# A change to a kernel

A Trainium2 kernel in Tile. Each change is traced through the code before it is run; then its result is given, and at the end why.

## The inputs

From the reference program:

~~~python
D_MODEL = 1024
BATCH = 1
SEQ = 256
DEPTH = 1
GLA_HEADS = 4
GLA_DK = D_MODEL // 2
GLA_DV = D_MODEL
GLA_DKH = GLA_DK // GLA_HEADS
GLA_DVH = GLA_DV // GLA_HEADS
GATE_RANK = 16
GATE_TAU = 16.0
CHUNK = 64
CONV_DIM = D_MODEL
CONV_WIDTH = 3
IN_SIZES = (GLA_DK, GLA_DK, GLA_DV, GATE_RANK, GLA_DV, CONV_DIM, CONV_DIM, CONV_DIM, D_MODEL, D_MODEL)
IN_COLS = sum(IN_SIZES)
IN_SPLITS = tuple(int(s) for s in np.cumsum(IN_SIZES)[:-1])
N_GROUPS = 8
EXPERTS_PER_GROUP = 8
N_EXPERTS = N_GROUPS * EXPERTS_PER_GROUP
TOP_K = 2
D_EXPERT = D_MODEL // 2
MOE_BLOCK = 256
EPS = 1e-6
kernel_name = "hybrid_gla_shortconv_hiermoe_adaln"
_drawn_inputs = setup_inputs
def setup_inputs(seed: int = 0) -> dict:
    key = jax.random.key(seed)
    ks = jax.random.split(key, 24)
    D, L = D_MODEL, DEPTH
    def nrm(k, shape, scale):
        return jax.random.normal(k, shape, jnp.float32) * scale
    return {
        "x": nrm(ks[0], (BATCH, SEQ, D), 1.0),
        "c": nrm(ks[1], (BATCH, D), 1.0),
        "mod_w": nrm(ks[2], (L, D, 6 * D), 0.5 * D ** -0.5),
        "mod_b": nrm(ks[3], (L, 6 * D), 0.02),
        "norm1_g": 1.0 + nrm(ks[4], (L, D), 0.02),
        "w_in": nrm(ks[5], (L, D, IN_COLS), D ** -0.5),
        "gate_w2": nrm(ks[6], (L, GATE_RANK, GLA_DK), GATE_RANK ** -0.5),
        "gate_b": nrm(ks[7], (L, GLA_DK), 0.1),
        "gla_norm_g": 1.0 + nrm(ks[8], (L, GLA_DV), 0.02),
        "conv_w": nrm(ks[9], (L, CONV_WIDTH, CONV_DIM), CONV_WIDTH ** -0.5),
        "w_gla_out": nrm(ks[10], (L, GLA_DV, D), GLA_DV ** -0.5),
        "w_conv_out": nrm(ks[11], (L, CONV_DIM, D), CONV_DIM ** -0.5),
        "w_out": nrm(ks[12], (L, D, D), D ** -0.5),
        "norm2_g": 1.0 + nrm(ks[13], (L, D), 0.02),
        "router_group_w": nrm(ks[14], (L, D, N_GROUPS), D ** -0.5),
        "router_group_b": nrm(ks[15], (L, N_GROUPS), 0.01),
        "router_expert_w": nrm(ks[16], (L, D, N_EXPERTS), D ** -0.5),
        "router_expert_b": nrm(ks[17], (L, N_EXPERTS), 0.01),
        "expert_w1": nrm(ks[18], (L, N_EXPERTS, D, D_EXPERT), D ** -0.5),
        "expert_w3": nrm(ks[19], (L, N_EXPERTS, D, D_EXPERT), D ** -0.5),
        "expert_w2": nrm(ks[20], (L, N_EXPERTS, D_EXPERT, D), D_EXPERT ** -0.5),
        "final_norm_g": 1.0 + nrm(ks[21], (D,), 0.02),
    }
def setup_inputs(seed=0):
    import zlib
    import numpy as np
    out = dict(_drawn_inputs(seed))
    spreads = {}
    factors = {'norm1_g': 5.977,
     'gate_w2': 3.72,
     'gate_b': 8.0,
     'gla_norm_g': 64.0,
     'norm2_g': 24.999,
     'router_group_b': 64.0,
     'router_expert_b': 64.0,
     'final_norm_g': 7.704}
    for name, (base, spread) in spreads.items():
        noise = np.random.default_rng([zlib.crc32(name.encode()), seed]).standard_normal(out[name].shape)
        drawn = base * np.exp(spread * noise) if base else spread * noise
        out[name] = __import__('jax').numpy.asarray(drawn.astype(out[name].dtype))
    for name, factor in factors.items():
        out[name] = (out[name] * factor).astype(out[name].dtype)
    return out
~~~

## The kernel

This version passes the check below. Parts that the changes do not touch are left out, as marked.

~~~python
from contextlib import ExitStack
import concourse.bass as bass
import concourse.tile as tile
from concourse import mybir
from concourse._compat import with_exitstack
F32 = mybir.dt.float32
F32R = mybir.dt.float32r
BF = mybir.dt.bfloat16
I32 = mybir.dt.int32
U32 = mybir.dt.uint32
AF = mybir.ActivationFunctionType
OP = mybir.AluOpType
AX = mybir.AxisListType
D = 1024
KT = 8
TOK = 256
TT = 2
H = 4
NE = 64
CAP = 32
EPG = 4
NGRP = NE // EPG
NU = 12
NOV = 15
# ... lines 25 to 30 stand in the diff
LA = 5
SPLIT = ("T6", "T7", "T3")
EPS = 1e-6
CB, CN1, CN2, CGG, CCW, CGB, NCOL = 0, 48, 56, 64, 72, 96, 100
class Stream:
    def __init__(self, nc, pool, ring, blocks, units):
        self.nc, self.pool, self.ring, self.blocks, self.units = nc, pool, ring, blocks, units
        self.nb, self.at, self.last = 0, {}, {}
        self.tiles, self.tags, self.n = {}, {}, 0
    def bfree(self, i):
        if self.nb < len(self.blocks):
            key, src = self.blocks[self.nb]
            self.nb += 1
# ... lines 44 to 61 left out
    def free(self, tag):
        if self.n == len(self.units):
            return
        key, pieces = self.units[self.n]
        self.n += 1
        t = self.slot(tag)
        self.tiles[key], self.tags[key] = t, tag
        for dst, src in pieces:
            self.nc.sync.dma_start(dst(t), src)
    def done(self, key, keep=False):
        tag = self.tags.pop(key)
        del self.tiles[key]
        if not keep:
            self.free(tag)
        return tag
@with_exitstack
def trunk_kernel(ctx: ExitStack, tc: tile.TileContext, xT: bass.AP, c: bass.AP, modw: bass.AP,
                 cols: bass.AP, win: bass.AP, wgd: bass.AP, gw2: bass.AP, wr: bass.AP,
                 rb: bass.AP, fg: bass.AP, ew: bass.AP, out: bass.AP):
    nc = tc.nc
    V, S, T, G = nc.vector, nc.scalar, nc.tensor, nc.gpsimd
    sm = ctx.enter_context(tc.tile_pool(name="sm", bufs=1))
    big = ctx.enter_context(tc.tile_pool(name="big", bufs=1))
    pm = ctx.enter_context(tc.tile_pool(name="pm", bufs=1, space=bass.MemoryType.PSUM))
    pz_cm = tc.tile_pool(name="pz", bufs=1, space=bass.MemoryType.PSUM)
    pz = pz_cm.__enter__()
    ctx.enter_context(tc.manual_schedule())
    rot = {"m": 0, "z": 0}
    mring = [0, 1, 2, 3]
    def mt(*shape):
        i = mring[rot["m"] % len(mring)]
        rot["m"] += 1
        return pm.tile([128, *(shape or (512,))], F32, name="m", tag=f"M{i}")
    def zt(*shape):
        i = rot["z"] % 4
        rot["z"] += 1
        return pz.tile([128, *(shape or (2, TOK))], F32, name="z", tag=f"Z{i}")
    def bcast_rows(ap, n):
# ... lines 100 to 112 stand in the diff
    for n, b in enumerate(MODS):
        mod_at.setdefault(b, []).append((4 + n // 4, n % 4))
    blocks = []
# ... lines 116 to 123 stand in the diff
        for m, i in mod_at.get(j - LA, ()):
            blocks.append((("m", m, i), modw[m, :, 1024 * i:1024 * i + 1024]))
    units = []
    last = NGRP - 1
    for g in range(NGRP):
        for u in range(NU):
            if g < last or u < KT:
                units.append((("e", g, u), [(lambda t: t, ew[g, u])]))
                continue
            c0, cw, fs = LASTW[u - KT]
            pieces = []
            for n, f in enumerate(fs):
                src = ew[g, KT + f].rearrange("p (j d) -> p j d", j=EPG)[:, :, c0:c0 + cw]
                pieces.append((lambda t, n=n, w=EPG * cw: t[:, n * w:n * w + w].rearrange("p (j d) -> p j d", j=EPG),
                               src))
            units.append((("e", g, u), pieces))
    ring = big.tile([128, NB, 1024], F32, name="ring", tag="R")
    st = Stream(nc, big, ring, blocks, units)
    def unit(*u):
        return st.tiles[u].rearrange("p (b k) -> p b k", b=4)
    xt = big.tile([128, 4, 1024], F32, name="xt", tag="T5")
    cB, scr = xt[:, 2], xt[:, 3]
# ... lines 146 to 154 stand in the diff
    wgt = e11[:, 1024:1280].rearrange("p (k r) -> p k r", k=KT)
    gw2t = e11[:, 1536:2048]
    gdt = e11[:, 2048:2304]
    jp = e11[:, 2304:2432].bitcast(I32)
    gt2 = sm.tile([128, 1024], F32, name="gt")
    wrt = gt2[:, 0:576].rearrange("p (k e) -> p k e", k=KT)
    rbt = gt2[:, 576:648]
# ... lines 162 to 169 stand in the diff
    ident = sm.tile([128, 128], F32, name="ident")
    V.tensor_scalar(ident, jp, 0.0, None, op0=OP.is_equal)
    cmask = sm.tile([128, 128], I32, name="cmask")
    V.tensor_scalar(cmask, jp, 0.0, None, op0=OP.is_ge)
# ... lines 174 to 181 stand in the diff
    G.iota(iog, pattern=[[128, NGRP + 4]], base=0, channel_multiplier=0,
           allow_small_or_imprecise_dtypes=True)
    G.memset(smask, 1.0)
    G.memset(smask.rearrange("p (c t) -> p c t", t=64)[:, :, 0:1], 0.0)
    P1 = sm.tile([128, 2, TT, 128], F32, name="P1")
    G.memset(P1, 0.0)
    for h in range(H):
        G.memset(P1[32 * h:32 * h + 1, h // 2, h % 2], 1.0)
    scr2 = sm.tile([128, 256], F32, name="scr2")
    modc = sm.tile([128, 48], F32, name="modc")
    dum = sm.tile([128, 1], F32, name="dum")
    def mod_blk(i, b):
        V.scalar_tensor_tensor(scr, st.block("m", i, b), 1.0, cB, op0=OP.mult, op1=OP.mult,
                               accum_out=modc[:, 4 * i + b:4 * i + b + 1])
        st.bdone("m", i, b)
    def mod_add(i):
        s = slice(4 * i, 4 * i + 4)
        V.tensor_add(modc[:, s], modc[:, s], colt[:, CB + 4 * i:CB + 4 * i + 4])
    t8 = big.tile([128, 2, 2048], F32, name="t8", tag="T8")
    xnt, hf = (t8[:, i].rearrange("p (k t) -> p k t", k=KT) for i in range(2))
    A1 = sm.tile([128, KT], F32, name="A1")
    hhl = big.tile([128, 2, KT, TOK], F32R, name="hhl", tag="T4")
    hl = (hhl[:, 0], hhl[:, 1])
# ... lines 205 to 211 stand in the diff
            mod_blk(2 * i, b)
            mod_blk(2 * i + 1, b)
        S.activation(A1[:, k:k + 1], modc[:, 8 * i + b:8 * i + b + 1], AF.Identity,
                     scale=colt[:, CN1 + k:CN1 + k + 1], bias=b1[:, k:k + 1])
        sh = modc[:, 8 * i + 4 + b:8 * i + 5 + b]
        S.activation(sh, sh, AF.Identity, bias=colt[:, CB + 8 * i + 4 + b:CB + 8 * i + 5 + b])
        S.activation(hf[:, k], xnt[:, k], AF.Identity, scale=A1[:, k:k + 1], bias=sh)
        S.copy(hl[0][:, k], hf[:, k])
    def h_lo(k):
        V.tensor_sub(hl[1][:, k], hf[:, k], hl[0][:, k].bitcast(F32))
    for i in range(2):
        ps = mt()
        T.matmul(ps, onesf[0:1, :], crow[:, 512 * i:512 * i + 512], start=True, stop=True)
        S.activation(cB[:, 512 * i:512 * i + 512], ps, AF.Silu)
# ... lines 226 to 251 stand in the diff
        return p % 3 if p <= XS else (p - XS - 1) % 2
    def sp(b):
        return spt[sp_slot(b)][:, b % 2]
    def split_h(b):
        if b >= len(items):
            return
        kind, n, i = items[b]
        S.copy(sp(b)[:, 0], st.block("w", n, i))
    def split_l(b):
        if b >= len(items):
            return
        kind, n, i = items[b]
        t = sp(b)
        V.tensor_sub(t[:, 1], st.block("w", n, i), t[:, 0].bitcast(F32))
        st.bdone("w", n, i)
    PASSES = ((0, 0), (0, 1), (1, 0))
    def mm_blk(b, ps, rhs, k0=0, k1=KT, clear=True):
        t = sp(b).rearrange("p s (k m) -> p s k m", k=KT)
        for k in range(k0, k1):
# ... lines 271 to 284 stand in the diff
            for n, (ws, rs) in enumerate(PASSES):
                for hh in range(2):
                    T.matmul(pv[tt][hh], hl[rs][:, kk, 128 * tt:128 * tt + 128],
                             t[:, ws, 512 * hh:512 * hh + 512],
# ... lines 289 to 304 stand in the diff
    def late_loads():
        S.dma_start(wrt, wr)
        S.dma_start(rbt, bcast_rows(rb, 72))
    L = {}
    t9 = big.tile([128, 4, 1024], F32, name="t9", tag="T9")
    gb = big.tile([128, 4, H, TOK], F32, name="gb", tag="T10")
    la, bb, eb, enb = (t9[:, i].rearrange("p (h t) -> p h t", h=H) for i in range(4))
    L["sr"], L["osq"] = (t9[:, 2 * i:2 * i + 2].rearrange("p a (k t) -> p (a k) t", t=TOK) for i in range(2))
    L["v"] = t8[:, 0].rearrange("p (t d) -> p t d", t=2)
    L["o"] = hf
    ekb, qt, kt_, ks = (gb[:, i] for i in range(4))
    decay = sm.tile([128, H, 4], F32, name="decay")
    b4 = bb.rearrange("p h (c t) -> p (h c) t", t=64)
    def gate0():
        ps = zt(512)
        for k in range(KT):
            j = k % 4
            T.matmul(ps[32 * j:32 * j + 32, :TOK], wgt[:, k], hf[:, k], start=(k < 4), stop=(k >= 4))
        L["pg"] = ps
    def gate0b():
        S.copy(gdt, L["pg"][:, :TOK])
    def gate1(i):
        ps = zt()
        for j in range(2):
            h = 2 * i + j
            T.matmul(ps[:, j], gw2t[:, 128 * h:128 * h + 128], gdt, start=True, stop=True)
        L["pg", i] = ps
    def gate_abs():
        for h in range(H):
            S.activation(bb[:, h], L["pg", h // 2][:, h % 2], AF.Abs, bias=colt[:, CGB + h:CGB + h + 1])
    def gate_min():
        for h in range(H):
            S.activation(la[:, h], L["pg", h // 2][:, h % 2], AF.Relu, bias=ngb[:, h:h + 1], scale=-1.0)
    def gate2():
        S.activation(bb, bb, AF.Exp, scale=-1.0)
    def gate3():
        S.activation(bb, bb, AF.Ln, bias=onec)
    def gate4():
        V.tensor_add(la, la, bb)
        V.tensor_tensor_scan(fl(bb), smask, fl(la), 0.0, op0=OP.mult, op1=OP.add)
    def gate5():
        S.activation(eb, bb, AF.Exp, scale=-1.0 / 16)
    def gate6():
        V.tensor_sub(ekb.rearrange("p h (c t) -> p (h c) t", t=64),
                     b4[:, :, 63:64].to_broadcast([128, 16, 64]), b4)
    def gate7():
        V.tensor_copy(decay, eb.rearrange("p h (c t) -> p h c t", t=64)[:, :, :, 63])
    def gate8():
        S.activation(enb, bb, AF.Exp, scale=1.0 / 16)
        S.activation(ekb, ekb, AF.Exp, scale=-1.0 / 16)
    def gla_setup():
        g2 = big.tile([128, 4, 1024], F32, name="gc", tag="T11")
        L["kst"] = g2[:, 0].rearrange("p (t d) -> p t d", t=2)
        L["at"] = g2[:, 1].rearrange("p (t h i) -> p t h i", t=2, h=H)
        for ch, i in ((1, 2), (2, 3), (3, 0)):
            L["S", ch] = g2[:, i].rearrange("p (h d) -> p h d", h=H)
        G.memset(g2[:, 1], 0.0)
    def gla_kst():
        L["pk"] = []
        for tt in range(TT):
            ps = mt(H, 128)
            for h in range(H):
                T.transpose(ps[:, h], ks[:, h, 128 * tt:128 * tt + 128], ident)
            L["pk"].append(ps)
    def gla_kst2():
        for tt in range(TT):
            S.copy(L["kst"][:, tt], fl(L["pk"][tt]))
    def gla_attn():
        L["pa"] = []
        for tt in range(TT):
            s = slice(128 * tt, 128 * tt + 128)
            ps = mt(H, 128)
            for h in range(H):
                T.matmul(ps[:, h], kt_[:, h, s], qt[:, h, s], start=True, stop=True)
            L["pa"].append(ps)
    def gla_attn2(tt):
        V.copy_predicated(L["at"][:, tt], cmask[:, None, :].to_broadcast([128, H, 128]), L["pa"][tt])
    def gla_state(*chs):
        for ch in chs:
            L["ps", ch] = [mt(2, 256) for _ in range(2)]
        for h in range(H):
            for ch in chs:
                tt, r = ch // 2, slice(64 * (ch % 2), 64 * (ch % 2) + 64)
                T.matmul(L["ps", ch][h // 2][:, h % 2], L["kst"][r, tt, 128 * h:128 * h + 128],
                         L["v"][r, tt, 256 * h:256 * h + 256], start=True, stop=True)
    def gla_state2(ch):
        new = L["S", ch + 1]
        for h in range(H):
            if ch == 0:
                S.copy(new[:, h], L["ps", ch][h // 2][:, h % 2])
            else:
                V.scalar_tensor_tensor(new[:, h], L["S", ch][:, h], decay[:, h, ch:ch + 1],
                                       L["ps", ch][h // 2][:, h % 2], op0=OP.mult, op1=OP.add)
    def gla_o(h):
        ps = mt(2, TOK)
        vt = L["v"]
        for a in range(2):
            f = 256 * h + 128 * a
            for tt in range(TT):
                s = slice(128 * tt, 128 * tt + 128)
                T.matmul(ps[:, a, s], vt[:, tt, f:f + 128], L["at"][:, tt, h],
                         start=(a == 0 and tt == 0), stop=False, skip_group_check=True)
            for ch in range(1, 4):
                s = slice(64 * ch, 64 * ch + 64)
                T.matmul(ps[:, a, s], L["S", ch][:, h, 128 * a:128 * a + 128], qt[:, h, s],
                         start=False, stop=(a == 1 and ch == 3), skip_group_check=True)
        L["po", h] = ps
    def gla_o2(h):
        S.copy(L["o"][:, 2 * h:2 * h + 2], L["po", h])
        S.activation(L["osq"][:, 2 * h:2 * h + 2], L["po", h], AF.Square)
    def gla_ss():
        ps = mt()
        for a in range(2):
            for h in range(H):
                T.matmul(ps[32 * h:32 * h + 32, :TOK], onesf[:, :32], L["osq"][:, 2 * h + a],
                         start=(a == 0), stop=(a == 1))
        L["pr"] = ps
    def gla_ss2():
        S.activation(scr2, L["pr"][:, :TOK], AF.Sqrt, bias=epsc, scale=1.0 / 256)
    def gla_ss3():
        V.reciprocal(scr2, scr2)
    def gla_ss4():
        L["rso"] = []
        for h in range(H):
            if h % 2 == 0:
                L["rso"].append(mt(2, TOK))
            T.matmul(L["rso"][h // 2][:, h % 2], P1[:, h // 2, h % 2], scr2, start=True, stop=True)
    def o_norm(h):
        oT = L["o"]
        o = oT[:, 2 * h:2 * h + 2]
        V.tensor_mul(o, o, L["rso"][h // 2][:, h % 2:h % 2 + 1].to_broadcast([128, 2, TOK]))
        for k in (2 * h, 2 * h + 1):
            V.scalar_tensor_tensor(oT[:, k], oT[:, k], colt[:, CGG + k:CGG + k + 1], L["sr"][:, k],
                                   op0=OP.mult, op1=OP.mult)
    def put_h(dst, x, s):
        S.copy(dst[:, 0, s], x)
    def put_l(dst, x, s):
# ... lines 442 to 455 stand in the diff
                                       t[:, d:], op0=OP.mult, op1=OP.add)
    todo = {}
    def at(i, f, *a):
        todo.setdefault(i, []).append((f, a))
    def first(i, f, *a):
# ... lines 461 to 512 stand in the diff
            if i == 3:
                at(b, mod_add, m)
    A2 = sm.tile([128, KT], F32, name="A2")
    B2 = modc[:, 24:32]
    rconst = sm.tile([128, 72], F32, name="rconst")
    ssq = sm.tile([128, TT, 5], F32, name="ssq")
    r8 = xt[:, 2:4].rearrange("p a b -> p (a b)")
    def pre_router():
        V.scalar_tensor_tensor(A2, modc[:, 32:40], 1.0, colt[:, CN2:CN2 + 8], op0=OP.add, op1=OP.mult)
        ps = mt()
        for k in range(KT):
            T.matmul(ps[:, :72], B2[:, k:k + 1].to_broadcast([128, 128]), wrt[:, k],
                     start=(k == 0), stop=(k == KT - 1))
        V.tensor_add(rconst, ps[:, :72], rbt)
        V.tensor_mul(wrt, wrt, A2[:, :, None].to_broadcast([128, KT, 72]))
        S.activation(dum, epsc, AF.Sqrt)
    at(74, pre_router)
    def x1_out(k, ps):
        V.scalar_tensor_tensor(xres[:, k], ps, modc[:, 16 + k:17 + k], xres[:, k], op0=OP.mult, op1=OP.add)
    def x1_logits(k, pt):
        for tt in range(TT):
            s = slice(128 * tt, 128 * tt + 128)
            T.transpose(pt(tt), xres[:, k, s], ident)
            T.matmul(L["pl"][:, tt, :72], xres[:, k, s], wrt[:, k], start=(k == 0 and tt == 0),
                     stop=(k == 7), skip_group_check=True)
    def x1_stats(q):
        pt = mt(TT, 2, 128)
        for j in range(2):
            x1_logits(2 * q + j, lambda tt: pt[:, tt, j])
        for tt in range(TT):
            S.activation(scr2, fl(pt[:, tt]), AF.Square, accum_out=ssq[:, tt, q:q + 1])
        acc4 = L["acc"].rearrange("p t (q d) -> p t q d", q=4)
        S.copy(acc4[:, :, q], pt.rearrange("p t j d -> p t (j d)"))
    def x1_stat(k):
        pt = [mt(128) for _ in range(TT)]
        x1_logits(k, lambda tt: pt[tt])
        c = slice(128 * k, 128 * k + 128)
        V.tensor_copy(L["acc"][:, 1, c], pt[1])
        S.activation(scr2[:, 0:128], pt[0], AF.Square, accum_out=ssq[:, 0, k - 3:k - 2])
        V.scalar_tensor_tensor(scr2[:, 128:256], L["acc"][:, 1, c], 1.0, L["acc"][:, 1, c], op0=OP.mult, op1=OP.mult,
                               accum_out=ssq[:, 1, k - 3:k - 2])
        S.copy(L["acc"][:, 0, c], pt[0])
# ... lines 555 to 564 stand in the diff
                                   op0=OP.mult, op1=OP.mult)
    def k_evac(j):
        s = slice(2 * j, 2 * j + 2)
        V.tensor_mul(ks[:, s], pk[j], ekb[:, s])
        V.tensor_mul(kt_[:, s], pk[j], enb[:, s])
# ... lines 570 to 585 stand in the diff
                (V.tensor_copy if tt else S.copy)(L["v"][:, tt, 512 * hh:512 * hh + 512], pv[tt][hh])
# ... lines 587 to 593 stand in the diff
            at(b + 1, x1_stat, 4 + i)
            return
        half = int(n[1:])
        q = 2 * half + i // 2
        s = slice(2 * q, 2 * q + 2)
        if i % 2 == 0:
            return
# ... lines 601 to 611 stand in the diff
            pre(b + 4, b_evac, q, ps)
            at(b + 5, b_high, q)
            at(b + 6, b_low, q)
        elif kind in "ag":
            if kind == "a" and q == 0:
                L["sg"] = big.tile([128, 2, KT, TOK], F32, name="sg", tag="T8")
            S.activation(L["sg"][:, 0 if kind == "a" else 1, s], ps, AF.Sigmoid)
# ... lines 619 to 625 stand in the diff
            y, t = L["sg"][:, 0, s], L["sg"][:, 1, s]
            V.tensor_mul(t, t, ps)
            V.tensor_add(y, y, t)
            put_h(L["yhl"], y, s)
            if q < 3:
                at(b + 1, put_l, L["yhl"], y, s)
            else:
                put_l(L["yhl"], y, s)
                at(b, st.free, "T9")
                at(b + 2, o_setup)
        elif kind == "O":
# ... lines 637 to 639 left out
    def o_setup():
        wk = big.tile([128, 2, TT, D], F32, name="wk", tag="T8")
        L["acc"], L["h2"] = wk[:, 0], wk[:, 1]
        L["pl"] = mt(2, 128)
        mring.remove((rot["m"] - 1) % 4)
        rot["m"] = 0
    def run(b):
        for f, a in todo.pop(b, []):
            f(*a)
    pend = None
    nb = len(items)
    for b in range(LA):
# ... lines 652 to 669 stand in the diff
            evac(b, *pend)
        run((b, "pre"))
# ... lines 672 to 681 stand in the diff
            if n == "O0" and i == 0:
                mm_blk(b, ps[:, 0], rhs, 0, 6)
                mm_blk(b + 1, ps[:, 1], rhs, 0, 6, clear=False)
                mm_blk(b, ps[:, 0], rhs, 6, 8)
            elif n == "O0" and i == 1:
                mm_blk(b, ps[:, 1], rhs, 6, 8)
            elif n == "O1" and i >= 2:
# ... lines 689 to 691 left out
        pend = (kind, n, i, ps)
        if b % 2 and all(sp_slot(a) != sp_slot(b) for a in range(b + 1, nb)):
            st.free(SPLIT[sp_slot(b)])
    st.free("T4")
    evac(nb, *pend)
    run(nb)
    run(nb + 1)
    acc, h2 = L["acc"], L["h2"]
    assert not todo
    rs = sm.tile([128, 4], F32, name="rs")
    pl = L["pl"]
    V.tensor_reduce(rs[:, 2:4], ssq, axis=AX.X, op=OP.add)
    S.activation(rs[:, 0:2], rs[:, 2:4], AF.Sqrt, bias=epsc, scale=1.0 / D)
    V.reciprocal(rs[:, 0:2], rs[:, 0:2])
# ... lines 706 to 729 left out
    osum = sm.tile([128, 2, 64], BF, name="osum")
    def keep_warm(n):
        for _ in range(n):
            T.matmul(warm, ident, xres[:, 0:2].rearrange("p k t -> p (k t)"), start=True, stop=True)
    warm = zt(512)
    rank = sm.tile([128, 2, 2], F32, name="rank")
    dst = sm.tile([128, 2, 2], F32, name="dst")
    dov = sm.tile([128, 2, 2], F32, name="dov")
    wt = sm.tile([128, 2, 2], F32, name="wt")
    dg = sm.tile([128, 4, NGRP], F32, name="dg")
    dgo = sm.tile([128, 4, 4], F32, name="dgo")
    ebi = sm.tile([128, 3, 16], I32, name="ebi")
    for tt in range(TT):
        V.scalar_tensor_tensor(lg[:, tt], pl[:, tt, :72], rs[:, tt:tt + 1], rconst, op0=OP.mult, op1=OP.add)
    for tt in range(TT):
        V.max(gm[:, tt], lg[:, tt, :8])
    for tt in range(TT):
        V.max_index(gi[:, tt], gm[:, tt], lg[:, tt, :8])
    for tt in range(TT):
        S.activation(h2[:, tt], acc[:, tt], AF.Copy, scale=rs[:, tt:tt + 1])
    V.tensor_tensor(off8, io[:, None, :8].to_broadcast([128, 2, 8]), gi[:, :, 0:1].to_broadcast([128, 2, 8]),
                    op=OP.not_equal)
    V.scalar_tensor_tensor(lm.rearrange("p t (g e) -> p t g e", g=8), off8[:, :, :, None].to_broadcast([128, 2, 8, 8]),
                           -3.0e38, lg[:, :, 8:72].rearrange("p t (g e) -> p t g e", g=8), op0=OP.mult, op1=OP.add)
    for tt in range(TT):
        V.max(em[:, tt], lm[:, tt])
    for tt in range(TT):
        V.max_index(ei[:, tt], em[:, tt], lm[:, tt])
    V.tensor_tensor(OO, io[:, None, None, :64].to_broadcast([128, 2, 2, 64]),
                    ei[:, :, 0:2, None].to_broadcast([128, 2, 2, 64]), op=OP.is_equal)
# ... lines 760 to 762 left out
    pc = mt(4, 64)
    T.matmul(pc[:, 0], tri, osum[:, 0], start=True, stop=True)
    T.matmul(pc[:, 1], tri, osum[:, 1], start=True, stop=False)
    T.matmul(pc[:, 1], onesb, osum[:, 0], start=False, stop=True)
    T.matmul(pc[:, 2], onesb, osum[:, 0], start=True, stop=False)
    T.matmul(pc[:, 2], onesb, osum[:, 1], start=False, stop=True)
    keep_warm(WARM[1])
    for tt in range(TT):
# ... lines 771 to 774 left out
    V.tensor_scalar(big8, rank, float(CAP), 8192.0, op0=OP.is_ge, op1=OP.mult)
    V.tensor_add(dst, dst, big8)
    S.copy(cnt, pc[:, 2])
    pz_cm.__exit__(None, None, None)
    pa = ctx.enter_context(tc.tile_pool(name="pa", bufs=2, space=bass.MemoryType.PSUM))
    mring[:] = [(mring[0] + i) % 4 for i in range(4)]
    rot["m"] = 0
    def weights():
        V.tensor_scalar(nm[:, :, 0], gm[:, :, 0], -1.0, None, op0=OP.mult)
        V.tensor_scalar(nm[:, :, 1], em[:, :, 0], -1.0, None, op0=OP.mult)
        for tt in range(TT):
            S.activation(ex[:, 0:8], lg[:, tt, :8], AF.Exp, bias=nm[:, tt, 0:1], accum_out=zz[:, tt, 0:1])
            S.activation(ex, lm[:, tt], AF.Exp, bias=nm[:, tt, 1:2], accum_out=zz[:, tt, 1:2])
            S.activation(pw[:, tt], em[:, tt, 0:2], AF.Exp, bias=nm[:, tt, 1:2])
        V.reciprocal(zz, zz)
        for tt in range(TT):
            V.tensor_scalar(pw[:, tt], pw[:, tt], zz[:, tt, 1:2], None, op0=OP.mult)
        V.tensor_add(rs[:, 2:4], pw[:, :, 0], pw[:, :, 1])
        V.reciprocal(rs[:, 2:4], rs[:, 2:4])
        for tt in range(TT):
            V.tensor_scalar(wt[:, tt], pw[:, tt], rs[:, 2 + tt:3 + tt], zz[:, tt, 0:1], op0=OP.mult, op1=OP.mult)
    def overflow_tables():
        V.tensor_scalar(xb, cnt, float(CAP), None, op0=OP.is_gt)
        for m in range(2, 8):
            V.scalar_tensor_tensor(xb, cnt, float(CAP * m), xb, op0=OP.is_gt, op1=OP.add)
        V.tensor_tensor_scan(incl, onesf[:, :64], xb, 0.0, op0=OP.mult, op1=OP.add)
        V.tensor_sub(excl, incl, xb)
        for k, ot in enumerate((O1, O2)):
# ... lines 803 to 805 left out
        V.scalar_tensor_tensor(dov, ovs, float(CAP), rank, op0=OP.mult, op1=OP.add)
        V.tensor_scalar(big8, rank, float(CAP), 8192.0, op0=OP.is_lt, op1=OP.mult)
        V.scalar_tensor_tensor(dov, dov, -float(CAP), big8, op0=OP.add, op1=OP.add)
        V.tensor_sub(dgo, dov.rearrange("p t k -> p (t k)")[:, :, None].to_broadcast([128, 4, 4]),
                     iog[:, None, 0:4].to_broadcast([128, 4, 4]))
        cmp = gt2[:, 0:NOV * 64].rearrange("p (b e) -> p b e", b=NOV)
        V.tensor_tensor(cmp, incl[:, None, :].to_broadcast([128, NOV, 64]),
                        io[:, :NOV, None].to_broadcast([128, NOV, 64]), op=OP.is_le)
        V.memset(ebi, 0)
        ef = fl(pr)[:, 0:NOV]
        V.tensor_reduce(ef, cmp, axis=AX.X, op=OP.add)
# ... lines 817 to 820 left out
    Pm = sm.tile([128, TT, 128], F32, name="Pm")
# ... lines 822 to 828 left out
    def gather_part(xg, i):
        ps = mt(2, 128)
        for j in range(2):
            for tt in range(TT):
                f = 256 * i + 128 * j
                T.matmul(ps[:, j], h2[:, tt, f:f + 128], Pm[:, tt], start=(tt == 0), stop=(tt == 1))
        for j in range(2):
            k = 2 * i + j
            if i % 2 == 0:
                S.activation(xg[:, k], ps[:, j], AF.Identity, bias=B2[:, k:k + 1], scale=A2[:, k:k + 1])
# ... lines 839 to 845 left out
        for tt in range(TT):
# ... lines 847 to 849 left out
        ps = mt(TT, 128)
        for tt in range(TT):
# ... lines 852 to 871 left out
    def evac_y(ps, c0=0, c1=D):
        V.tensor_mul(X["y"][:, c0:c1], ps[:, c0:c1], X["g2r"][:, c0:c1])
    def combine(key, c0=0, c1=D):
        pwt = X["w", key]
        for c in range(c0, c1, 512):
            w = min(512, c1 - c)
            s = slice(c, c + w)
            for tt in range(TT):
                ps = mt()
                T.matmul(ps[:, :w], pwt[:, tt], X["y"][:, s], start=True, stop=True)
                V.tensor_add(acc[:, tt, s], acc[:, tt, s], ps[:, :w])
    for tt in range(TT):
        V.tensor_scalar(P1[:, 0, tt], io, dst[:, tt, 0:1], None, op0=OP.is_equal)
    for tt in range(TT):
        V.scalar_tensor_tensor(Pm[:, tt], io, dst[:, tt, 1:2], P1[:, 0, tt], op0=OP.is_equal, op1=OP.add)
    X["xg"] = [xt[:, i].rearrange("p (k s) -> p k s", k=KT) for i in range(2)]
    X["y"], X["g2r"] = xt[:, 2], xt[:, 3]
    X[0] = X["xg"][0]
    def after_start():
        V.tensor_sub(dg, dst.rearrange("p t k -> p (t k)")[:, :, None].to_broadcast([128, 4, NGRP]),
                     iog[:, None, 0:NGRP].to_broadcast([128, 4, NGRP]))
        for tt in range(TT):
# ... lines 894 to 896 left out
        S.activation(dum, epsc, AF.Silu)
    def after_start2():
        slot_weights(0)
        for hh in range(2):
            p = mt(4, 128)
            for k in range(4):
                cc = 40 + 4 * hh + k
                T.transpose(p[:, k], modc[:, cc:cc + 1].to_broadcast([128, 128]), ident)
            S.copy(X["g2r"][:, 512 * hh:512 * hh + 512], fl(p))
    def overflow(tag):
        n = nc.values_load(ebi[0:1, 0, 15:16], min_val=0, max_val=NOV)
        rows = ew.rearrange("g u p (j d) -> (g u p) j d", j=EPG)
        with tc.If(n > 0):
            for og in range(4):
                with tc.If(n > 4 * og):
                    nb = min(4, NOV - 4 * og)
                    regs = []
                    for j in range(nb):
                        b = 4 * og + j
                        regs.append((G.value_load(ebi[0:1, 1, b:b + 1], min_val=0, max_val=NGRP - 1),
                                     G.value_load(ebi[0:1, 2, b:b + 1], min_val=0, max_val=EPG - 1)))
                    def load(u):
                        t = st.slot(tag).rearrange("p (j d) -> p j d", j=EPG)
                        for j in range(EPG):
                            hi, lo = regs[min(j, nb - 1)]
                            G.dma_start(t[:, j:j + 1], rows[bass.ds(hi * (NU * 128) + u * 128, 128),
                                                                 bass.ds(lo, 1)])
# ... lines 924 to 927 left out
                    ps = pa.tile([128, D], F32, name="a")
                    for u in range(KT):
                        l1_unit(ps, "o", u, load(u))
                    act(ps)
                    ps = pa.tile([128, D], F32, name="a")
                    for f in range(4):
                        l2_unit(ps, f, load(KT + f))
# ... lines 935 to 939 left out
    for g in range(NGRP):
        if g == OVG:
            combine(g - 1)
            held = st.done(("e", g - 1, NU - 1), keep=True)
# ... lines 944 to 947 left out
            st.free(held)
        ps = pa.tile([128, D], F32, name="a")
        for u in range(KT):
# ... lines 951 to 953 left out
            st.done(("e", g, u))
# ... lines 955 to 964 left out
        if g == last:
            S.dma_start(fgr, bcast_rows(fg, D))
        act(ps)
        ps = pa.tile([128, D], F32, name="a")
        if g < last:
            for f in range(4):
                l2_unit(ps, f, unit("e", g, KT + f))
                if not (g + 1 == OVG and f == 3):
                    st.done(("e", g, KT + f))
            evac_y(ps)
    S.activation(dum, epsc, AF.Sqrt)
    def last_mm(u):
        c0, cw, fs = LASTW[u]
        w = st.tiles["e", last, KT + u].rearrange("p (n j d) -> p n j d", n=len(fs), j=EPG)
        for n, f in enumerate(fs):
            for j in range(EPG):
                T.matmul(ps[32 * j:32 * j + 32, c0:c0 + cw], gT[:, f, 32 * j:32 * j + 32], w[:, n, j],
                         start=(f == 0), stop=(f == 3))
    def last_part(n, c0, c1, tail=False):
        evac_y(ps, c0, c1)
        combine(last, c0, c1)
        for tt in range(TT):
            a = acc[:, tt, c0:c1]
            if tail and tt == 1:
                V.scalar_tensor_tensor(sq[:, c0:c1], a, 1.0, a, op0=OP.mult, op1=OP.mult,
                                       accum_out=ssq[:, tt, n:n + 1])
            else:
                S.activation(sq[:, c0:c1], a, AF.Square, accum_out=ssq[:, tt, n:n + 1])
    def last_weigh(c0, c1):
        V.tensor_mul(acc[:, :, c0:c1], acc[:, :, c0:c1], fgr[:, None, c0:c1].to_broadcast([128, TT, c1 - c0]))
# ... lines 995 to 1002 left out
    last_part(2, 768, D, True)
    V.tensor_reduce(rs[:, 2:4], ssq[:, :, 0:3], axis=AX.X, op=OP.add)
    S.activation(rs[:, 0:2], rs[:, 2:4], AF.Sqrt, bias=epsc, scale=1.0 / D)
    last_weigh(768, D)
    V.reciprocal(rs[:, 0:2], rs[:, 0:2])
    for hh in range(2):
        s = slice(512 * hh, 512 * hh + 512)
        V.tensor_scalar(acc[:, 0, s], acc[:, 0, s], rs[:, 0:1], None, op0=OP.mult)
        nc.sync.dma_start(out[0:128, s], acc[:, 0, s])
        S.activation(acc[:, 1, s], acc[:, 1, s], AF.Copy, scale=rs[:, 1:2])
        S.dma_start(out[128:256, s], acc[:, 1, s])
_INS = ["xT", "c", "modw", "cols", "win", "wgd", "gw2", "wr", "rb", "fg", "ew"]
def layouts(inp):
    import numpy as np
    a = {k: np.asarray(v) for k, v in inp.items()}
    def col(v):
        return v.reshape(-1, 128).T
    def fm(w):
        return w.reshape(KT, 128, 4, 128).transpose(1, 2, 0, 3).reshape(128, 4096)
    units = [(1, 0), (0, 0), (1, 1), (0, 1)] + [(ch, i) for ch in (2, 3, 4, 5) for i in range(2)]
    mw = a["mod_w"][0].reshape(D, 6, 2, 4, 128).transpose(1, 2, 4, 3, 0)
    mods = [mw[u].reshape(128, 4096) for u in units]
    modw = np.stack(mods)
    mb = a["mod_b"][0].reshape(6, 2, 512)
    mb = np.concatenate([mb[u] for u in units])
    cols = np.concatenate([col(mb), col(a["norm1_g"][0]), col(a["norm2_g"][0]), col(a["gla_norm_g"][0]),
                           col(a["conv_w"][0]), col(a["gate_b"][0])], axis=1)
# ... lines 1030 to 1036 stand in the diff
    for n in ("w_gla_out", "w_conv_out", "w_out"):
        win += [fm(a[n][0][:, 512 * i:512 * i + 512]) for i in range(2)]
    w13 = np.concatenate([a["expert_w1"][0], a["expert_w3"][0]], axis=2).reshape(NGRP, EPG, KT, 128, 1024)
    w2 = a["expert_w2"][0].reshape(NGRP, EPG, 4, 128, 1024)
    ew = np.concatenate([w13, w2], axis=2).transpose(0, 2, 3, 1, 4).reshape(NGRP, NU, 128, 4096)
    rw = np.concatenate([a["router_group_w"][0], a["router_expert_w"][0]], axis=1)
    return {
        "xT": a["x"][0].T.reshape(KT, 128, TOK).transpose(1, 0, 2).reshape(128, KT, TOK),
        "c": a["c"][0],
        "modw": modw, "cols": cols, "win": np.stack(win),
        "wgd": np.pad(w[:, 2048:2064].reshape(KT, 128, 16).transpose(1, 0, 2), ((0, 0), (0, 0), (0, 16))),
        "gw2": np.tile(np.pad(a["gate_w2"][0], ((0, 16), (0, 0))), (4, 1)),
        "wr": rw.reshape(KT, 128, 72).transpose(1, 0, 2),
# ... lines 1050 to 1052 left out
def kernel(**inputs):
# ... lines 1054 to 1058 left out
    for name, a in layouts(inputs).items():
        a = np.ascontiguousarray(a)
        arrays[f"in_{name}_dram"] = a
        args[name] = nc.dram_tensor(f"in_{name}_dram", a.shape, mybir.dt.from_np(a.dtype), kind="ExternalInput").ap()
    res = nc.dram_tensor("out_0_dram", (TOK, D), F32, kind="ExternalOutput").ap()
# ... lines 1064 to 1066 left out
    return r.results[0]["out_0_dram"].reshape(1, TOK, D)
~~~

## The check

Each version is built for the chip and then run in the instruction-level simulator with its race detector on. The run must end, and the outputs must be finite and agree with the reference within bounds. A version can fail by a data race, a semaphore race, a deadlock, NaN or inf, wrong values, a read of memory that it has not written, or a refusal by the build. The simulator fills memory that was never written with NaN and refuses most reads of bytes that still belong to an earlier tile. Tile gives a tile its slot at its first write; tiles of one tag take their slots in the order in which the code first writes them, while other ready work may be reordered; a deadlock over slots is found when the kernel is built.

## Change 1, to the kernel above

~~~diff
--- before.py
+++ after.py
@@ -25,6 +25,7 @@
 LASTW = ((0, 512, (0, 1)), (0, 512, (2, 3)), (512, 256, (0, 1, 2, 3)), (768, 256, (0, 1, 2, 3)))
 NB = 12
 WARM = (4, 2)
+START = (8, 4, 4)
 XS = 38
 MODS = (19, 24, 26, 26, 27, 28, 28, 29, 29, 30, 30, 31, 31, 31, 32, 32, 33, 47, 47, 49, 52, 52, 53, 53, 55, 56, 57,
         57, 59, 60, 62, 65)
@@ -100,13 +101,12 @@
         return bass.AP(tensor=ap.tensor, offset=ap.offset, ap=[[0, 128], [1, n]])
     def fl(t):
         return t.rearrange("p a b -> p (a b)")
-    worder = ["v0", "v1", "q", "k", "r0", "r1", "c0", "c1", "h0", "h1", "b0", "b1",
+    worder = ["v0", "v1", "qk0", "qk1", "r0", "r1", "c0", "c1", "h0", "h1", "b0", "b1",
               "a0", "a1", "g0", "g1", "A0", "A1", "C0", "C1", "O0", "O1"]
     wpos = {n: i for i, n in enumerate(worder)}
     items = []
-    for half, vn in (("A", "v0"), ("B", "v1")):
-        items += [("v" + half, vn, i) for i in range(4)]
-        items += [(n + half, n, i + 2 * (half == "B")) for n in "qk" for i in range(2)]
+    for k in range(KT):
+        items += [("v", f"v{k // 4}", k % 4), ("qk", f"qk{k // 4}", k % 4)]
     for n in worder[4:]:
         items += [(n[0], n, i) for i in range(4)]
     mod_at = {}
@@ -116,8 +116,8 @@
     for j in range(len(items) + LA):
         if j < len(items):
             kind, n, i = items[j]
-            if kind[0] == "v":
-                o = 2 * (kind == "vB")
+            if kind == "v":
+                o = 2 * int(n[1:])
                 blocks += [(("m", o, i), modw[o, :, 1024 * i:1024 * i + 1024]),
                            (("m", o + 1, i), modw[o + 1, :, 1024 * i:1024 * i + 1024])]
             blocks.append((("w", n, i), win[wpos[n], :, 1024 * i:1024 * i + 1024]))
@@ -146,9 +146,9 @@
     xres = xt[:, 0:2].rearrange("p a (k t) -> p (a k) t", t=TOK)
     e11 = big.tile([128, 4096], F32, name="e11", tag="T11")
     crow = e11[0:1, 3072:4096]
-    nc.sync.dma_start(crow, bass.AP(tensor=c.tensor, offset=c.offset, ap=[[D, 1], [1, D]]))
+    S.dma_start(crow, bass.AP(tensor=c.tensor, offset=c.offset, ap=[[D, 1], [1, D]]))
     for i in range(2):
-        nc.sync.dma_start(xres[:, 4 * i:4 * i + 4], xT[:, 4 * i:4 * i + 4])
+        (S if i else nc.sync).dma_start(xres[:, 4 * i:4 * i + 4], xT[:, 4 * i:4 * i + 4])
     colt = sm.tile([128, NCOL], F32, name="colt")
     S.dma_start(colt, cols)
     smask = e11[:, 0:1024]
@@ -162,8 +162,15 @@
     for i in range(NB):
         st.bfree(i)
     G.iota(jp, pattern=[[1, 128]], base=0, channel_multiplier=-1)
+    onesb = sm.tile([128, 128], BF, name="onesb")
+    V.memset(onesb, 1.0)
     onesf = sm.tile([128, 128], F32, name="onesf")
     V.memset(onesf, 1.0)
+    cold = zt(512)
+    def start_warm(n):
+        for _ in range(n):
+            T.matmul(cold, onesb, onesb[:, None, :].to_broadcast([128, 4, 128]), start=True, stop=True)
+    start_warm(START[0])
     epsc = sm.tile([128, 1], F32, name="epsc")
     V.memset(epsc, EPS)
     onec = onesf[:, 0:1]
@@ -174,8 +181,6 @@
     V.memset(cmask[0:64, 64:128], 0)
     tri = sm.tile([128, 128], BF, name="tri")
     V.tensor_scalar(tri, jp, 0.0, None, op0=OP.is_gt)
-    onesb = sm.tile([128, 128], BF, name="onesb")
-    V.memset(onesb, 1.0)
     io = sm.tile([128, 128], F32, name="io")
     G.iota(io, pattern=[[1, 128]], base=0, channel_multiplier=0, allow_small_or_imprecise_dtypes=True)
     iog = sm.tile([128, NGRP + 4], F32, name="iog")
@@ -205,7 +210,7 @@
     b1 = sm.tile([128, KT], F32, name="b1")
     ngb = sm.tile([128, H], F32, name="ngb")
     def xnorm(k):
-        V.tensor_mul(xnt[:, k], xres[:, k], rstd1 if k else pr1[:, :TOK])
+        (G if k else V).tensor_mul(xnt[:, k], xres[:, k], rstd1)
     def h_mod(k):
         i, b = k // 4, k % 4
         if k > 0:
@@ -226,26 +231,22 @@
     V.tensor_mul(xnt[:, 0:4], xres[:, 0:4], xres[:, 0:4])
     S.activation(xnt[:, 4:8], xres[:, 4:8], AF.Square)
     S.activation(dum, epsc, AF.Sqrt)
-    for n in (4, 2, 1):
-        V.tensor_add(xnt[:, 0:n], xnt[:, 0:n], xnt[:, n:2 * n])
-    ps = mt(2, 256)
-    for tt in range(TT):
-        T.matmul(ps[:, tt, 0:1], xnt[:, 0, 128 * tt:128 * tt + 128], onec, start=True, stop=True)
-    rc = sm.tile([128, TT], F32, name="rc")
-    S.activation(rc, ps[:, :, 0], AF.Sqrt, bias=epsc, scale=1.0 / D)
+    start_warm(START[1])
+    ps = mt()
+    for k in range(KT):
+        T.matmul(ps[:, :TOK], onesf, xnt[:, k], start=(k == 0), stop=(k == KT - 1))
+    start_warm(START[2])
+    rstd1 = scr2
+    S.activation(rstd1, ps[:, :TOK], AF.Sqrt, bias=epsc, scale=1.0 / D)
     for i in range(2):
         V.tensor_scalar(b1[:, 4 * i:4 * i + 4], colt[:, CB + 8 * i:CB + 8 * i + 4], 1.0, None, op0=OP.add)
     V.tensor_mul(b1, b1, colt[:, CN1:CN1 + 8])
     V.tensor_scalar(ngb, colt[:, CGB:CGB + H], -1.0, None, op0=OP.mult)
     mod_blk(0, 0)
-    V.reciprocal(rc, rc)
-    pr1 = mt()
-    for tt in range(TT):
-        T.transpose(pr1[:, 128 * tt:128 * tt + 128], rc[:, tt:tt + 1].to_broadcast([128, 128]), ident)
-    rstd1 = scr2
-    S.copy(rstd1, pr1[:, :TOK])
     mod_blk(1, 0)
-    xnorm(0)
+    V.reciprocal(rstd1, rstd1)
+    for k in range(KT):
+        xnorm(k)
     spt = [big.tile([128, 2, 2, 1024], F32R, name="sp", tag=t) for t in SPLIT]
     def sp_slot(b):
         p = b // 2
@@ -271,14 +272,14 @@
             for n, (ws, rs) in enumerate(PASSES):
                 T.matmul(ps, t[:, ws, k], rhs[rs][:, k], start=(clear and k == 0 and n == 0),
                          stop=(k == KT - 1 and n == 2), skip_group_check=True)
-    def mm_half(b, kind, i, pb):
-        t = sp(b).rearrange("p s (j k m) -> p s j k m", j=2, k=4)
-        for j in range(2):
-            for k in range(4):
-                for n, (ws, rs) in enumerate(PASSES):
-                    T.matmul(pb[i % 2][:, j], t[:, ws, j, k], hl[rs][:, k + 4 * (i // 2)],
-                             start=(kind[1] == "A" and j == 0 and k == 0 and n == 0),
-                             stop=(kind[1] == "B" and j == 1 and k == 3 and n == 2), skip_group_check=True)
+    def mm_qk(b, kk):
+        t = sp(b).rearrange("p s (h m) -> p s h m", h=2 * H)
+        for h in range(2 * H):
+            pb = (pq, pk)[h // H][h % H // 2]
+            for n, (ws, rs) in enumerate(PASSES):
+                T.matmul(pb[:, h % 2], t[:, ws, h], hl[rs][:, kk],
+                         start=(kk == 0 and h % 2 == 0 and n == 0),
+                         stop=(kk == KT - 1 and h % 2 == 1 and n == 2), skip_group_check=True)
     def mm_v(b, kk, pv):
         t = sp(b)
         for tt in range(TT):
@@ -289,16 +290,13 @@
                              start=(kk == 0 and n == 0), stop=(kk == 7 and n == 2))
     def prep(b):
         kind, n, i = items[b]
-        k = 4 * (kind == "vB") + i
-        if kind[0] == "v":
-            h_mod(k)
+        if kind == "v":
+            h_mod(b // 2)
         if b > 0:
             split_l(b - 1)
         split_h(b)
-        if kind[0] == "v":
-            if k < KT - 1:
-                xnorm(k + 1)
-            h_lo(k)
+        if kind == "v":
+            h_lo(b // 2)
     def small_loads():
         S.dma_start(wgt, wgd)
         S.dma_start(gw2t, gw2)
@@ -442,14 +440,14 @@
         V.tensor_sub(dst[:, 1, s], x, dst[:, 0, s].bitcast(F32))
     def o_split(h, f):
         if f is put_h and h == 0:
-            L["ohl"] = big.tile([128, 2, KT, TOK], F32R, name="ohl", tag="T10")
+            L["ohl"] = big.tile([128, 2, KT, TOK], F32R, name="ohl", tag="T11")
         f(L["ohl"], L["o"][:, 2 * h:2 * h + 2], slice(2 * h, 2 * h + 2))
     def conv_tap0(s):
         for k in range(s.start, s.stop):
-            S.activation(L["cu"][:, 1, k], L["cu"][:, 0, k], AF.Identity, scale=colt[:, CCW + 16 + k:CCW + 17 + k])
+            S.activation(cu1[:, k], cu0[:, k], AF.Identity, scale=colt[:, CCW + 16 + k:CCW + 17 + k])
     def conv_taps(s):
         for k in range(s.start, s.stop):
-            u, t = L["cu"][:, 0, k], L["cu"][:, 1, k]
+            u, t = cu0[:, k], cu1[:, k]
             for j in (1, 0):
                 d = 2 - j
                 V.scalar_tensor_tensor(t[:, d:], u[:, :TOK - d], colt[:, CCW + 8 * j + k:CCW + 8 * j + k + 1],
@@ -461,52 +459,52 @@
         todo.setdefault((i, "first"), []).append((f, a))
     def pre(i, f, *a):
         todo.setdefault((i, "pre"), []).append((f, a))
-    at(1, small_loads)
-    at(12, late_loads)
-    first(12, lambda: v_evac())
-    at(13, gate0)
-    first(14, gate0b)
-    at(14, gate1, 0)
-    at(14, gate1, 1)
-    first(15, gate_abs)
-    pre(15, gate_min)
-    first(16, gate2)
-    first(17, gate3)
-    at(17, gate4)
-    at(18, gate6)
-    first(19, gate5)
-    first(20, gate8)
-    at(20, gate7)
-    at(20, lambda: k_evac(0))
-    at(21, lambda: k_evac(1))
-    at(22, lambda: q_evac())
-    at(22, gla_setup)
-    at(24, gla_kst)
-    at(25, gla_attn)
-    first(25, gla_kst2)
-    pre(26, gla_attn2, 0)
-    pre(26, gla_attn2, 1)
-    at(26, gla_state, 0, 1)
-    first(27, gla_state2, 0)
-    pre(27, gla_state2, 1)
-    at(28, gla_state, 2)
-    pre(29, gla_state2, 2)
-    at(30, gla_o, 0)
-    at(30, gla_o, 1)
-    first(31, gla_o2, 0)
-    first(31, gla_o2, 1)
-    at(31, gla_o, 2)
-    at(31, gla_o, 3)
-    first(32, gla_o2, 2)
-    first(32, gla_o2, 3)
-    at(33, gla_ss)
-    first(34, gla_ss2)
-    pre(35, gla_ss3)
-    at(36, gla_ss4)
+    at(8, small_loads)
+    at(14, late_loads)
+    first(15, lambda: v_evac())
+    at(16, gate0)
+    first(17, gate0b)
+    at(17, gate1, 0)
+    at(17, gate1, 1)
+    first(18, gate_abs)
+    pre(18, gate_min)
+    first(19, gate2)
+    first(20, gate3)
+    at(20, gate4)
+    at(21, gate6)
+    first(22, gate5)
+    first(23, gate8)
+    at(23, gate7)
+    at(23, lambda: k_evac(0))
+    at(24, lambda: k_evac(1))
+    at(25, lambda: q_evac())
+    at(25, gla_setup)
+    at(27, gla_kst)
+    at(28, gla_attn)
+    first(28, gla_kst2)
+    pre(29, gla_attn2, 0)
+    pre(29, gla_attn2, 1)
+    at(29, gla_state, 0, 1)
+    first(30, gla_state2, 0)
+    pre(30, gla_state2, 1)
+    at(31, gla_state, 2)
+    pre(32, gla_state2, 2)
+    at(33, gla_o, 0)
+    at(33, gla_o, 1)
+    first(34, gla_o2, 0)
+    first(34, gla_o2, 1)
+    at(34, gla_o, 2)
+    at(34, gla_o, 3)
+    first(35, gla_o2, 2)
+    first(35, gla_o2, 3)
+    at(36, gla_ss)
+    first(37, gla_ss2)
+    pre(38, gla_ss3)
+    at(39, gla_ss4)
     for h in range(H):
-        at(38 + 2 * h, o_norm, h)
-        at(40 + 2 * h, o_split, h, put_h)
-        at(41 + 2 * h, o_split, h, put_l)
+        at(40 + 2 * h, o_norm, h)
+        at(42 + 2 * h, o_split, h, put_h)
+        at(43 + 2 * h, o_split, h, put_l)
     for b, ms in mod_at.items():
         for m, i in ms:
             at(b, mod_blk, m, i)
@@ -555,10 +553,9 @@
     pv = [[zt(512) for _ in range(2)] for _ in range(TT)]
     pk, pq = ([pm.tile([128, 2, TOK], F32, name="m", tag=f"M{2 * j + i}") for i in range(2)] for j in range(2))
     ps = None
-    def conv_setup():
-        L["cu"] = big.tile([128, 2, KT, TOK], F32, name="cu", tag="T11")
+    cu1, cu0 = (gb[:, 2 * i:2 * i + 2].rearrange("p a h t -> p (a h) t") for i in range(2))
     def c_evac(s, ps):
-        S.copy(L["cu"][:, 0, s], ps)
+        S.copy(cu0[:, s], ps)
     def q_evac():
         for j in range(2):
             V.scalar_tensor_tensor(qt[:, 2 * j:2 * j + 2], pq[j], 128.0 ** -0.5, eb[:, 2 * j:2 * j + 2],
@@ -570,16 +567,16 @@
     def b_evac(q, ps):
         if q == 0:
             L["chl"] = big.tile([128, 2, KT, TOK], F32R, name="chl", tag="T9")
-        x = L["cu"][:, 1, 2 * q:2 * q + 2]
+        x = cu1[:, 2 * q:2 * q + 2]
         V.tensor_mul(x, x, ps)
     def b_high(q):
         s = slice(2 * q, 2 * q + 2)
-        put_h(L["chl"], L["cu"][:, 1, s], s)
+        put_h(L["chl"], cu1[:, s], s)
     def b_low(q):
         s = slice(2 * q, 2 * q + 2)
-        put_l(L["chl"], L["cu"][:, 1, s], s)
+        put_l(L["chl"], cu1[:, s], s)
         if q == 3:
-            st.free("T11")
+            st.free("T10")
     def v_evac():
         for hh in range(2):
             for tt in range(TT):
@@ -587,7 +584,7 @@
     def r_evac(q, ps):
         S.activation(L["sr"][:, 2 * q:2 * q + 2], ps, AF.Silu)
     def evac(b, kind, n, i, ps):
-        if kind[0] in "vqk":
+        if kind in ("v", "qk"):
             return
         if n == "O1" and i >= 2:
             x1_out(4 + i, ps[i - 2][:, 0])
@@ -601,11 +598,9 @@
         if kind == "r":
             pre(b + 5, r_evac, q, ps)
         elif kind == "c":
-            if q == 0:
-                pre(b + 5, conv_setup)
             pre(b + 5, c_evac, s, ps)
         elif kind == "h":
-            V.tensor_mul(L["cu"][:, 0, s], L["cu"][:, 0, s], ps)
+            V.tensor_mul(cu0[:, s], cu0[:, s], ps)
             at(b + 1, conv_tap0, s)
             at(b + 2, conv_taps, s)
         elif kind == "b":
@@ -619,7 +614,7 @@
         elif kind == "A":
             V.tensor_mul(L["sg"][:, 0, s], L["sg"][:, 0, s], ps)
             if q == 3:
-                st.free("T10")
+                st.free("T11")
         elif kind == "C":
             if q == 0:
                 L["yhl"] = big.tile([128, 2, KT, TOK], F32R, name="yhl", tag="T4")
@@ -652,18 +647,18 @@
         prep(b)
     ahead = {}
     for b in range(LA, nb):
-        if items[b][0][0] not in "vqk":
+        if items[b][0] not in ("v", "qk"):
             ahead.setdefault(b - (LA if b // 2 <= XS + 2 else LA - 2), []).append(b)
     for b, (kind, n, i) in enumerate(items):
-        if i % 2 == 0 and kind[0] not in "vqk":
+        if i % 2 == 0 and kind not in ("v", "qk"):
             ps = (zt(), zt()) if n == "O1" and i == 2 else zt()
         nxts = ahead.get(b, ())
-        early = b + LA < nb and items[b + LA][0][0] in "vqk"
+        early = b + LA < nb and items[b + LA][0] in ("v", "qk")
         run((b, "first"))
         if early:
             prep(b + LA)
         for nxt in nxts:
-            if items[nxt - 1][0] == "kB":
+            if items[nxt - 1][0] == "qk":
                 split_l(nxt - 1)
             split_h(nxt)
         if pend:
@@ -672,10 +667,10 @@
         for nxt in nxts:
             split_l(nxt)
         run(b)
-        if kind[0] == "v":
-            mm_v(b, 4 * (kind == "vB") + i, pv)
-        elif kind[0] in "qk":
-            mm_half(b, kind, i, pq if kind[0] == "q" else pk)
+        if kind == "v":
+            mm_v(b, b // 2, pv)
+        elif kind == "qk":
+            mm_qk(b, b // 2)
         else:
             rhs = {"A": "ohl", "C": "chl", "O": "yhl"}.get(kind)
             rhs = hl if rhs is None else (L[rhs][:, 0], L[rhs][:, 1])
@@ -1030,7 +1025,7 @@
     w = a["w_in"][0]
     win = [w[512 * i:512 * i + 512, 1024:2048].reshape(4, 128, D).transpose(1, 0, 2).reshape(128, 4096)
            for i in range(2)]
-    win += [w[:, 512 * i:512 * i + 512].reshape(2, 4, 128, 4, 128).transpose(2, 0, 3, 1, 4).reshape(128, 4096)
+    win += [w[512 * i:512 * i + 512, 0:1024].reshape(4, 128, D).transpose(1, 0, 2).reshape(128, 4096)
             for i in range(2)]
     for base in (2064, 4112, 5136, 3088, 6160, 7184):
         win += [fm(w[:, base + 512 * i:base + 512 * i + 512]) for i in range(2)]
~~~

### Trace

**1. Diff in order.**
- `START`: adds warm-up counts.
- `worder`/`items`: 16 leading items, alternating "v" and "qk", in place of the vA/q/k/vB/q/k groups. Items 16..23 are still r, 24..31 c, 32..39 h, 40..47 b, 48..55 a.
- Loads: `crow` and half of `xT` move to the S queue.
- `onesb` moves up. `cold = zt(512)` is a new Z tile, written by warm-up matmuls.
- `xnorm` moves mostly to G. The rms sum is now eight matmuls, with `rstd1 = scr2`.
- `mm_half` becomes `mm_qk`; `prep` is simplified.
- `ohl` moves T10 -> T11; `cu` becomes the views `cu1`, `cu0` of `gb` (T10), and the two `st.free` tags swap.
- Schedule: gate and gla steps move three later (gate0 13 -> 16, gate1 14 -> 17); o_norm/o_split move two later.
- Host layout: the q and k columns are packed by row tile.

**2. Startup.** `cold` is a [128, 512] fp32 tile, one bank; the moving operand is `onesb` broadcast to [128, 4, 128], 512 columns, bf16, memset earlier. Nothing reads `cold`, so its values do not matter. The ones-matmul over `xnt[:, k]` gives the sum over all partitions on every row, `start` at k=0 only. `S.activation(rstd1, ...)` fills all 256 columns, then `V.reciprocal(rstd1, rstd1)` precedes every `xnorm`. G reads `xres`, `rstd1` and writes `xnt`, all SBUF, legal since only PSUM is barred from that engine. The squares in `xnt` are overwritten after the matmuls read them, an edge Tile tracks.

**3. `mm_qk`.** The weight block is row tile kk with 1024 columns: h=0..3 are q, 4..7 are k, matching `w[..., 0:1024]`. The banks are `pq[0], pq[1], pk[0], pk[1]`, two heads each. At kk=0 `start` is set for even h, n=0. The odd head starts without it in clear columns of the same bank; as the Trainium skill's PSUM page states, a cleared bit means overwrite. At kk=7 the last odd head stops. Values agree.

**4. Do `cu0`, `cu1` overwrite live gate planes?** `cu0` is `kt_, ks`; the first `c_evac` is pre(31), after `gla_kst` at 27 and `gla_attn` at 28. `cu1` is `ekb, qt`. `conv_tap0` q=0 runs at 35 into `ekb`, last read at 24. The `qt` half is first written for q=2 at 39, after `gla_o` at 34. Both regions are dead by then.

**5. T11, T9, T8.** `gc` is last read at 34; `ohl` is first written by `o_split(0, put_h)` at 42. `o_norm(3)` at 46 reads `sr` in T9; `chl` is created at pre(46) but first written by `b_high` at 47. `o_split(3, put_l)` runs at 49; `sg` writes T8 at evac 50. These margins hold.

**6. M tags.** Startup takes three `mt()` (two for c, one for the rms), so the next is M3. `gla_kst` at 27 uses M3, M0, after `k_evac` at 23/24 and `q_evac` at 25. `gla_attn` uses M1, M2. `gla_state` 0,1 at 29 uses M3, M0, M1, M2, whose readers are at first(28) and pre(29). No M tile is rewritten ahead of its reader.

**7. Z tags.** `i = rot["z"] % 4`, bufs=1. The order of calls is counted:
- `cold`: count 0, Z0.
- `pv`: counts 1..4, Z1, Z2, Z3, Z0.
- b=16: `ps = zt()` stands at the top of the loop body, before `run(b)`: count 5, Z1, for r q=0 (items 16, 17).
- `run(16)`: gate0, count 6, Z2.
- `run(17)`: gate1 twice, counts 7 and 8, Z3 and Z0.
- b=18: `ps = zt()`, count 9, Z1, for r q=1.

Is r q=0's Z1 read by b=18? Its evac is called at b=18 with pend = item 17, and that only does `pre(b + 5, r_evac, q, ps)`, so the read is in run((23, "pre")). The matmuls of item 18 into the new Z1 come five items earlier in code order.

**8. Was this so before?** Then gate0 and gate1 ran at 13 and 14: pv 0..3, gate 4..6, r q=0 7 (b=16), q=1 8, q=2 9, q=3 10, c q=0 11 at b=24. Z3 was reused at 24, after the read at 23. The move to 16/17 inserts three gate tiles between r q=0 and r q=1. `cold` only rotates the names; the gap of 9-5=4 stays without it.

**9. Can the wait resolve?** T at item 18 waits for the release of the first Z1 tile, hence for S to run `r_evac` q=0. On S, before pre(23), stand the `split_h` calls with LA=5: at b=19, nxt=24. `sp_slot(24)` is 12 % 3 = 0 and `sp_slot(18)` is 9 % 3 = 0, both half 0, so the bytes are the same. Thus `split_h(24)` must wait for item 18's matmuls to read `sp(18)`. T waits for S, and S in code order waits for T. As the Trainium skill states, the ScalarE queue is strict FIFO, so the later Silu cannot pass.

**10. Could a reordering escape it?** `r_evac` q=0 writes the first half of `la`, last read by `gate4` at 20, so with free scheduling it could be hoisted. But the code enters `tc.manual_schedule()`, and every piece is placed by "first", "pre" and `at`, which points to code order being kept. The exact mm_blk line for ordinary r items is left out; the O0 cases show it writing `ps[:, i]`.

**11. Weighing.** Values, new operands and the T10/T11 swap hold. The Z1 slot cycle between items 16 and 18 is the one fault found; under code order it is certain and would be met at build, before any data matters. The doubt is only whether the scheduler may hoist `r_evac`. Forecast: a deadlock over the Z slots.

Verdict before the run: it deadlocks (chance of passing: 13 in 100).

### Result

The version deadlocked.

~~~text
DeadlockException: Deadlock detected!
Tile gc_917 (needed by I-918, InstMemset from kernel.py::359) is waiting for a slot of tag 'T11' of pool 'big' (bufs=1); all of that tag's slots are held by e11_71.
Tile z_692 (needed by I-704, InstMatmult from kernel.py::273) is waiting for a slot of tag 'Z1' of pool 'pz' (bufs=1); all of that tag's slots are held by z_621.
If the tiles on a line above must be live at the same time, raise bufs= for their tag or give some of them another tag.
  line 1059, in kernel: with tile.TileContext(nc) as tc:
~~~

## Trying a fix

Steps 7 to 9 found this fault. `z_692`, needed by matmul `I-704`, is likely item 18's tile, and `z_621`, holder of 'Z1', likely the r q=0 tile read in pre(23). The `gc_917` line names 'T11': `e11_71` stays held because `gate4`, its `smask` reader at 20, sits behind the stall. A repair must give r q=1 the slot of gate0.

~~~diff
--- before.py
+++ after.py
@@ -467,4 +467,5 @@
     at(17, gate1, 0)
     at(17, gate1, 1)
+    at(17, lambda: rot.update(z=rot["z"] + 1))
     first(18, gate_abs)
     pre(18, gate_min)
~~~

Skipping count 9 gives r q=1 count 10, Z2, read by `gate0b` at first(17). The tiles of items 20 and 22 take Z3 and Z0, read at 18, and item 24 takes Z1, read in pre(23). Later tiles keep the spacing of the passing version, and no bank is added. `gc` should clear once `gate4` runs. The risk left is a second fault hidden behind the deadlock, in the moved T10/T11 views or in left-out lines. Chance of passing: 86 in 100.

The patched version passed the check.

The run confirms that skipping count 9 clears the Z1 cycle, and no second fault showed; the T11 wait went with it. The patched version was not run on a chip. The patch cures the fault for the check: it changes which slot later Z tiles take and adds no tile or bank. It gives up no part of the change. The try said "likely" where it matched tiles to items. Its "must" was too strict: r q=1 could also take the slot of a `gate1` tile, whose last read stands in pre(18), as long as the tiles of items 20 and 22 keep off Z1 too.

## Why change 1 failed

The rule behind the message: a tile that is still to be used holds the only slot of its tag, so the last use of the old tile must not wait for the new tile's writer, whether through its own operands or through an instruction ahead of it on its engine's queue.

Before the change the gates ran at 13 and 14, ahead of all r tiles. The four r tiles then took four names in a row, and the first name came back only at item 24, after pre(23).

On a chip. The build stops while the instructions are being ordered, so no program exists and nothing reaches a chip.

The trace in hindsight. The forecast was right. Steps 7 and 9 hold and decided the case. Step 10 rested partly on the left-out `mm_blk` line and on a reading of `tc.manual_schedule()` as keeping code order; the result shows that `r_evac` was not hoisted past the block. The message's T11 wait for `gc` was not foreseen; the patched version leaves T11 alone and passes, so that wait was a consequence. The trace named no second fault.

To carry over. When steps that take tiles from a rotating set of one-slot tags are moved among other takers, recount the rotation. For each reuse, check that the old tile's last use does not wait for the new tile's writer, through its operands or through an instruction ahead of it on its engine's queue.
